# A change to a kernel

A Trainium2 kernel in raw Bass. Each change is traced through the code before it is run; then its result is given, and at the end why.

## The inputs

From the reference program:

~~~python
D_MODEL = 1024
BATCH = 1
SEQ = 1024
DEPTH = 1
DA_HEADS = 8
DA_HEAD_DIM = 64
DA_V_DIM = 2 * DA_HEAD_DIM
DA_QK_WIDTH = DA_HEADS * 2 * DA_HEAD_DIM
DA_WIDTH = DA_HEADS * DA_V_DIM
ROPE_DIM = DA_HEAD_DIM // 4
ROPE_THETA = 500000.0
Q_BLOCK = 128
ML_HEADS = 8
ML_QK_DIM = 64
ML_V_DIM = 128
ML_QK_WIDTH = ML_HEADS * ML_QK_DIM
ML_V_WIDTH = ML_HEADS * ML_V_DIM
CONV_WIDTH = 4
CHUNK = 64
N_BRANCH = 2
D_FF = 4 * D_MODEL
EPS = 1e-6
SPLIT_SIZES = (DA_QK_WIDTH, DA_QK_WIDTH, DA_WIDTH,
               ML_QK_WIDTH, ML_QK_WIDTH, ML_V_WIDTH, ML_HEADS, ML_HEADS, ML_V_WIDTH,
               N_BRANCH * D_MODEL)
D_IN = sum(SPLIT_SIZES)
kernel_name = "hybrid_diffattn_mlstm_gated_block"
_drawn_inputs = setup_inputs
def setup_inputs(seed: int = 0) -> dict:
    key = jax.random.key(seed)
    ks = jax.random.split(key, 20)
    f32 = jnp.float32
    nrm = lambda k, shape, scale: jax.random.normal(k, shape, f32) * scale
    x = jax.random.normal(ks[0], (BATCH, SEQ, D_MODEL), f32)
    positions = jnp.broadcast_to(jnp.arange(SEQ, dtype=jnp.int32), (BATCH, SEQ))
    gate_b_i = nrm(ks[1], (DEPTH, ML_HEADS), 0.1)
    gate_b_f = jnp.linspace(3.0, 6.0, ML_HEADS, dtype=f32)[None, :] + nrm(ks[2], (DEPTH, ML_HEADS), 0.1)
    return {
        "x": x,
        "positions": positions,
        "norm_mix_w": 1.0 + nrm(ks[3], (DEPTH, D_MODEL), 0.02),
        "w_in": nrm(ks[4], (DEPTH, D_MODEL, D_IN), D_MODEL ** -0.5),
        "ml_gate_b": jnp.concatenate([gate_b_i, gate_b_f], axis=-1),
        "conv_w": nrm(ks[5], (DEPTH, CONV_WIDTH, 2 * ML_QK_WIDTH), CONV_WIDTH ** -0.5),
        "conv_b": nrm(ks[6], (DEPTH, 2 * ML_QK_WIDTH), 0.01),
        "da_lambda": nrm(ks[7], (DEPTH, 4, DA_HEAD_DIM), 0.1),
        "da_subln_w": 1.0 + nrm(ks[8], (DEPTH, DA_V_DIM), 0.02),
        "ml_norm_w": 1.0 + nrm(ks[9], (DEPTH, ML_V_WIDTH), 0.02),
        "w_proj_a": nrm(ks[10], (DEPTH, DA_WIDTH, D_MODEL), DA_WIDTH ** -0.5),
        "w_proj_b": nrm(ks[11], (DEPTH, ML_V_WIDTH, D_MODEL), ML_V_WIDTH ** -0.5),
        "w_out": nrm(ks[12], (DEPTH, D_MODEL, D_MODEL), D_MODEL ** -0.5),
        "norm_ffn_w": 1.0 + nrm(ks[13], (DEPTH, D_MODEL), 0.02),
        "w_ff1": nrm(ks[14], (DEPTH, D_MODEL, D_FF), D_MODEL ** -0.5),
        "w_ff2": nrm(ks[15], (DEPTH, D_FF, D_MODEL), D_FF ** -0.5),
        "final_norm_w": 1.0 + nrm(ks[16], (D_MODEL,), 0.02),
    }
def setup_inputs(seed=0):
    import zlib
    import numpy as np
    out = dict(_drawn_inputs(seed))
    spreads = {}
    factors = {'norm_mix_w': 3.204,
     'conv_b': 36.667,
     'da_subln_w': 80.67,
     'ml_norm_w': 108.69,
     'norm_ffn_w': 12.223,
     'final_norm_w': 23.556}
    for name, (base, spread) in spreads.items():
        noise = np.random.default_rng([zlib.crc32(name.encode()), seed]).standard_normal(out[name].shape)
        drawn = base * np.exp(spread * noise) if base else spread * noise
        out[name] = __import__('jax').numpy.asarray(drawn.astype(out[name].dtype))
    for name, factor in factors.items():
        out[name] = (out[name] * factor).astype(out[name].dtype)
    return out
~~~

## The kernel

This version passes the check below. Parts that the changes do not touch are left out, as marked.

~~~python
from contextlib import ExitStack
import numpy as np
import concourse.bass as bass
from concourse import mybir
P = 128
F32 = mybir.dt.float32
F32R = mybir.dt.float32r
I32 = mybir.dt.int32
ALU = mybir.AluOpType
ACT = mybir.ActivationFunctionType
AX_X = mybir.AxisListType.X
D = 1024
S = 1024
KT = D // P
TT = S // P
HALF = S // 2
NH = 8
DK = 64
# ... lines 19 to 23 left out
SCALE = DK ** -0.5
# ... lines 25 to 29 left out
HB = 6
# ... lines 31 to 59 left out
def part_slots(quarters):
    at = [s for s, n in enumerate(quarters) for _ in range(n)]
# ... lines 62 to 85 left out
def build(nc, x, x_rows, x_halves, positions, in_blocks, in_if, columns, da_lambda,
# ... lines 87 to 89 left out
    proj_d = nc.dram_tensor("proj_d", (N_PA, P, S), F32, kind="Internal").ap()
# ... lines 91 to 96 left out
    with ExitStack() as ctx:
        def sb(name, shape, dt=F32, scope=ctx):
            return scope.enter_context(nc.sbuf_tensor(name, shape, dt))
# ... lines 100 to 130 left out
        identr = sb("identr", [P, P], F32R, heads)
        keep = sb("keep", [P, P], F32, heads)
        mask = sb("mask", [P, 3 * P], F32R, heads)
        cosT = sb("cosT", [P, S], F32, heads)
        sinT = sb("sinT", [P, S], F32, heads)
        inv = sb("inv", [P, 1], F32, heads)
        ckq = sb("ckq", [P, CONV - 1 + S], F32, heads)
        kqs = sb("kqs", [P, S], F32, heads)
        sg = sb("sg", [P, S], F32, heads)
        qpad = sb("qpad", [P, S], F32, heads)
        v1 = sb("v1", [P, TT, VW], F32, heads)
        cst = sb("cst", [P, TT, VW], F32, heads)
        with ExitStack() as sc:
            xt = [sb(f"xt{i}", [P, KT, HALF], F32, sc) for i in range(2)]
            xsq = [nc.alloc_sbuf_tensor_at(f"xsq{i}", [P, 2, HALF], F32, offset=home["pair"] + 4096 * i) for i in range(XC)]
            ss = sb("ss", [P, TT], F32, sc)
            rstd0 = sb("rstd0", [P, TT], F32, sc)
            wif = sb("wif", [P, KT, 16], F32, sc)
            wifh = sb("wifh", [P, KT, P], F32R, sc)
            wifl = sb("wifl", [P, KT, P], F32R, sc)
            lamt = sb("lamt", [P, 4 * DK], F32, sc)
            lams = sb("lams", [P, 4], F32, sc)
            irow = sb("irow", [NH, S], F32, sc)
            frow = sb("frow", [NH, S], F32, sc)
            erow = sb("erow", [NH, S], F32, sc)
            mrow = sb("mrow", [NH, S], F32, sc)
            brow = sb("brow", [NH, S], F32, sc)
            wrow = sb("wrow", [NH, S], F32, sc)
            mprev = sb("mprev", [NH, TT], F32, sc)
            carry = sb("carry", [NH, S], F32, sc)
            yrow = sb("yrow", [P, S], F32, sc)
            last = sb("last", [P, P], F32, sc)
        urow = erow
# ... lines 164 to 172 stand in the diff
            at3 = sb("at3", [P, HALF], F32, sc)
            ath = sb("ath", [P, TT, P], F32R, sc)
            atl = sb("atl", [P, TT, P], F32R, sc)
            oo = sb("oo", [P, TT, DV], F32, sc)
            otmp = sb("otmp", [P, DV], F32, sc)
            sqj = sb("sqj", [P, DV], F32, sc)
            mx = sb("mx", [P, 2], F32, sc)
            nb = sb("nb", [P, 2], F32, sc)
            rs = sb("rs", [P, TT, 2], F32, sc)
            rr = sb("rr", [P, TT, 2], F32, sc)
            cc = sb("cc", [P, 1], F32, sc)
            sso = sb("sso", [P, TT], F32, sc)
            t8 = sb("t8", [P, TT], F32, sc)
            rsc = sb("rsc", [P, TT], F32, sc)
            nd = sb("nd", [P, TT, VW], F32, sc)
            osig = sb("osig", [P, S], F32, sc)
            hk = sb("hk", [P, TT, 4], F32, sc)
            hd = sb("hd", [P, TT], F32, sc)
            hc = sb("hc", [P, CONV + 1], F32, sc)
            hw = sb("hw", [P, 1], F32, sc)
            warm = sb("warm", [P, 1], F32, sc)
            ssm = sb("ssm", [P, TT], F32, sc)
            d1 = sb("d1", [P, TT], F32, sc)
            d2 = sb("d2", [P, TT], F32, sc)
            rm = sb("rm", [P, TT], F32, sc)
        def at_late(i):
            return at3[:] if i % 2 else at[:, HALF:]
        ckw = ckq[:, CONV - 1:].rearrange("p (c n) -> p c n", c=TT)
        ee = qraw
# ... lines 202 to 222 left out
        qh = [over(f"qh{i}", b, o, quarter, F32R) for i, (b, o) in enumerate(slots[0])]
        ql = [over(f"ql{i}", b, o + 8, quarter, F32R) for i, (b, o) in enumerate(slots[0])]
        xh = [over(f"xh{i}", b, o, quarter, F32R) for i, (b, o) in enumerate(slots[1])]
        xl = [over(f"xl{i}", b, o + 8, quarter, F32R) for i, (b, o) in enumerate(slots[1])]
# ... lines 227 to 237 left out
        sp_ = ps("scores", [P, 2, S])
        tr = ps("tr", [P, 512])
        ob = ps("ob", [P, 512])
        sbank = sp_[:, :, :].rearrange("p c (b n) -> p (c b) n", b=2)
# ... lines 242 to 275 left out
        roped, qk_hi, qk_lo = sem("roped"), sem("qk_hi"), sem("qk_lo")
        v_hi, v_lo = sem("v_hi"), sem("v_lo")
        s_done, nb_ready, exp_done, a_done = sem("s_done"), sem("nb_ready"), sem("exp_done"), sem("a_done")
# ... lines 279 to 305 left out
        def _(sp):
# ... lines 307 to 316 left out
            def store_pair(h, j):
                to = proj_d[bass.ds(h * HB + 2, 2)].rearrange("a p n -> p a n")
                for i in range(2):
                    t = slice((2 * j + i) * 2 * P, (2 * j + i + 1) * 2 * P)
                    sp.wait_ge(ev_ready[i], h * HB + 2 + j + 1)
                    sp.dma_start(to[:, :, t], ev[i][:].rearrange("p (a n) -> p a n", a=2)).then_inc(st[i], 16)
# ... lines 323 to 330 left out
                return proj_d[bass.ds(h * HB + b, 1)].rearrange("a p n -> (a p) n")
            def turned_rows(to, src, s_in):
                for c in range(2):
                    for half in range(2):
                        a, b = c * DK + half * 8, c * DK + (1 - half) * 8
                        sp.dma_start(to[a:a + 8, :], src[b:b + 8, :]).then_inc(s_in, 16)
            def att_loads(h):
                if isinstance(h, int) and h == 0:
                    sp.wait_ge(init_done, 7)
                for i in range(2):
                    sp.wait_ge(st[i], 16 * (h * HB + 2))
                wait(sp, qi_ready, h)
                sp.dma_start(kraw[:], head_src(h, 1)).then_inc(k_in, 16)
                wait(sp, kt_done, h)
                turned_rows(kqs, head_src(h, 1), k_in)
                wait(sp, nd_done, h)
                sp.dma_start(qraw[:], head_src(h, 0)).then_inc(q_in, 16)
                wait(sp, kq_ready, h)
                turned_rows(sg, head_src(h, 0), q_in)
                for i in range(2):
                    sp.wait_ge(st[i], 16 * (h * HB + 4))
                sp.dma_start(pr[:, 0, :], head_src(h, 2)).then_inc(v_in, 16)
                sp.dma_start(v1[:, :, 0:DV], head_src(h, 3).rearrange("p (t n) -> p t n", t=TT)).then_inc(mv_in, 16)
            def ml_loads(h):
                for i in range(2):
                    sp.wait_ge(st[i], 16 * (h * HB + HB))
                wait(sp, kv_done, h)
                sp.dma_start(ckq[:, CONV - 1:], head_src(h, 4)).then_inc(kq_in, 16)
# ... lines 359 to 365 stand in the diff
                    row = src[bass.ds(h, 1), :].rearrange("a n -> (a n)").partition_broadcast(P)
                    sp.dma_start(buf[:], row).then_inc(s_in, 16)
            def stage_in(k, src):
                if k >= KT + 2:
                    sp.wait_ge(stgb_lo, k - KT - 1)
                sp.dma_start(stg[k % 2][:], src).then_inc(stg_in[k % 2], 16)
            def x_load(i, c):
                sp.dma_start(xt[i][:, 2 * c:2 * c + 2, :].rearrange("p k n -> p (k n)"),
                             x_halves[i][:, 2 * c * HALF:(2 * c + 2) * HALF]).then_inc(x_in[XC if i else c], 16)
            for c in range(XC):
                x_load(0, c)
            sp.dma_start(ident[:], c_ident).then_inc(ident_in, 16)
            sp.dma_start(cols[:], columns).then_inc(cols_in, 16)
            wload_head(0, 0)
            sp.dma_start(wif[:].rearrange("p k n -> p (k n)"), in_if).then_inc(wif_in, 16)
            for c in range(XC):
                x_load(1, c)
            sp.wait_ge(x_sums, 1)
            for t in range(4, TT):
                sp.dma_start(xsq[t - 4][:].rearrange("p a n -> p (a n)"), x[0, t * P:(t + 1) * P, :]).then_inc(x_in[TOKENS_ON[t - 4]], 16)
            sp.dma_start(lamt[:], da_lambda[0].rearrange("a b -> (a b)").partition_broadcast(P)).then_inc(c_in, 16)
            sp.dma_start(carry[:], c_carry).then_inc(c_in, 16)
            sp.dma_start(last[:], c_last).then_inc(c_in, 16)
            wload_head(0, 1)
            sp.dma_start(cosT[:].bitcast(I32), positions[0].partition_broadcast(P)).then_inc(c2_in, 16)
            sp.dma_start(inv[:], c_inv).then_inc(c2_in, 16)
            sp.dma_start(sg[:, 0:3 * P], c_mask).then_inc(c2_in, 16)
            sp.dma_start(keep[:], c_keep).then_inc(c2_in, 16)
# ... lines 394 to 510 left out
            def store_turned(made, u, b12):
                done, t = 16 * made + 4 * u, ring[u % 2]
                for j, (op, src, s_st) in enumerate(((O_T3, t[0], st_ring[u % 2]), (O_T1, b12, st_t1),
# ... lines 514 to 516 left out
            def wo_stores(i):
                k = WO_ORDER[i]
                for half in range(2):
                    t = slice(half * HALF, (half + 1) * HALF)
                    sp.wait_ge(res_done, 2 * i + half + 1)
                    sp.dma_start(h1_d[k, :, t], res[:, k, t]).then_inc(h1_st[h1_stored(i, half)[0]], 16)
            def scaled_stores(i):
# ... lines 524 to 527 left out
                else:
                    for half, (op, s_st) in enumerate(((O_B21, st_b21), (O_B22, st_b22))):
# ... lines 530 to 598 left out
        def _(pe):
            def unit(n, slot, half, mh, ml, before_k=None, quarter=None, low=None):
# ... lines 601 to 605 left out
                t = slice(half * HALF, (half + 1) * HALF)
# ... lines 607 to 614 left out
            def token_unit(h, k, quarter=None):
# ... lines 616 to 620 left out
                for q in range(4) if quarter is None else (quarter,):
                    j, first = divmod(q, 2)
                    t = slice((2 * (k - 4) + j) * P, (2 * (k - 4) + j + 1) * P)
                    to = gp[half][:, j * 2 * P:(j + 1) * 2 * P]
                    for kk in range(4 * first, 4 * first + 4):
                        pe.matmul(to, r1h[:, kk, t], whp[:, kk].rearrange("p a n -> p (a n)"), start=(kk == 0), stop=False)
                        pe.matmul(to, r1h[:, kk, t], wlp[:, kk].rearrange("p a n -> p (a n)"), start=False, stop=False)
                        mm = pe.matmul(to, r1l[:, kk, t], whp[:, kk].rearrange("p a n -> p (a n)"), start=False, stop=(kk == KT - 1))
# ... lines 629 to 647 left out
            def first_half(i):
                t = slice(i * HALF, (i + 1) * HALF)
# ... lines 650 to 669 left out
                x_sums_part(c)
            warm_up(1)
            pe.wait_ge(ident_in, 16)
            x_spread(0)
            warm_up(2)
            first_half(0)
            first_half(1)
            def head_unit(h, k, quarter=None):
                b = k // 2
                if b in (2, 3):
                    token_unit(h, k, quarter)
                else:
                    unit(h * HB + b, b % 2, k % 2, r1h, r1l, quarter=quarter, low=low_done(h, b))
            for k in range(2, 2 * HB):
                head_unit(0, k)
                if k == 7:
                    pe.wait_ge(pro_dve, 4)
                    for c in range(TT):
                        mm = pe.transpose(sbank[:, c // 4, (c % 4) * P:(c % 4 + 1) * P], yrow[:, c * P:(c + 1) * P], ident[:])
                    mm.then_inc(pro_pe, 1)
                if k == 8:
                    pe.wait_ge(pro_act, 4)
                    pe.matmul(sbank[:, 2, 0:TT * NH], last[:], tk[:, :, 1, :], start=True, stop=True).then_inc(pro_pe, 1)
            def attend(h, s):
                if s == 0 and isinstance(h, int) and h == 0:
                    pe.wait_ge(pro_act, 7)
                    pe.wait_ge(init_done, 7)
                def scores():
# ... lines 698 to 704 stand in the diff
                        width = (i + 1) * P if i % 4 == 2 else -(-(i + 1) // 2) * 2 * P
# ... lines 706 to 723 stand in the diff
                        pe.wait_ge(qp_ready, h + 1)
                        pe.wait_ge(exp_done, 2 * TT * (h + 1))
                        for c in range(TT):
                            ch = slice(c * P, (c + 1) * P)
                            mm = pe.matmul(sp_[:, 0, ch], kqs[:, ch], qpad[:, ch], start=True, stop=True)
                        mm.then_inc(st_done, 1)
                        for c in range(TT):
                            ch = slice(c * P, (c + 1) * P)
                            mm = pe.transpose(sp_[:, 1, ch], kqs[:, ch], ident[:])
                        mm.then_inc(kt_done, 1)
                    if s == 12:
                        pe.wait_ge(pt_done, 4 * h + 4)
                        pe.wait_ge(mv_in, 16 * h + 16)
                        for c in range(TT - 1):
                            mm = pe.matmul(nd_at(c), ckw[:, c, :], v1[:, c, :], start=True, stop=True)
                        mm.then_inc(kv_done, 1)
                def weighted(part):
                    i = s - 5
                    if not 0 <= i < TT or (part and i < 4):
                        return
                    if part == 0:
                        if i >= 4:
                            pe.wait_ge(a_lo, 12 * h + tr_index(i, True))
                            for j in range(4, i + 1):
                                mm = pe.transpose(tr[:, (j - 4) * P:(j - 3) * P], at_late(i)[:, (j - 4) * P:(j - 3) * P], ident[:])
                            mm.then_inc(tr_done, 1)
                        else:
# ... lines 751 to 758 left out
                    for j in range(4, i + 1) if part else range(min(4, i + 1)):
                        pe.matmul(ob[:, 0:2 * DV], ath[:, j, :], vs[:, j, :], start=(j == 0), stop=False)
                        mm = pe.matmul(ob[:, 0:2 * DV], atl[:, j, :], vs[:, j, :], start=False, stop=(j == i))
                    if part or i < 4:
# ... lines 763 to 783 left out
                if s == 13:
                    pe.wait_ge(c_done, h + 1)
                    pe.wait_ge(qi_ready, h + 1)
                    for c in range(TT):
                        ch = slice(c * P, (c + 1) * P)
# ... lines 789 to 793 left out
                    for i, bank in enumerate((tr, ob)):
# ... lines 795 to 797 left out
                if s == 15:
                    pe.wait_ge(hm_ready, h + 1)
                    pe.wait_ge(ot_out, 2 * h + 2)
                    for i, bank in enumerate((tr, ob)):
# ... lines 802 to 804 left out
            def head_round(h, att):
                for s in range(SLOTS):
                    for part in range(8 * HB):
                        if QUARTER_AT[part] == s:
                            head_unit(h, part // 4, part % 4)
# ... lines 810 to 836 left out
            def stage_unit(s, u, between=None):
# ... lines 838 to 853 left out
                for k in range(UN):
                    cols = slice(u * P, (u + 1) * P)
                    pe.matmul(bank, qh[s % 3][:, k, cols], xh[s % 3][:, k, :], start=first and k == 0, stop=False,
                              skip_group_check=True)
                    pe.matmul(bank, qh[s % 3][:, k, cols], xl[s % 3][:, k, :], start=False, stop=False,
                              skip_group_check=True)
                    mm = pe.matmul(bank, ql[s % 3][:, k, cols], xh[s % 3][:, k, :], start=False, stop=(k == UN - 1),
                                   skip_group_check=True)
# ... lines 862 to 894 left out
            def out_sums(bank, to, half, src):
                for t in range(4):
                    c = slice(t * P, (t + 1) * P) if src is not sq2 else slice((4 * half + t) * P, (4 * half + t + 1) * P)
                    mm = pe.matmul(bank[:, to + 4 * t:to + 4 * t + 4], src[:, c], ones[:, 0:4], start=True, stop=True)
# ... lines 899 to 932 left out
        def _(act):
            def split_hi(n, half_n, slot):
                act.wait_ge(w_loaded[slot], 16 * half_n + 16)
                wait(act, gemm_done, 2 * n - 2)
                act.activation(wh[slot][:], raw[slot][:], ACT.Copy).then_inc(w_hi, 1)
            def head_split(h, b):
# ... lines 939 to 942 left out
                act.activation(w_parts(b, b)[0], raw[slot][:], ACT.Copy).then_inc(w_hi, 1)
            def evac(n, half, pair=False):
                wait(act, st[half], 16 * n)
                act.wait_ge(gemm_done, 2 * n + half + 1)
                if pair:
                    act.activation(ev[half][:].rearrange("p (a t n) -> p t a n", a=2, t=2),
                                   gp[half][:].rearrange("p (t a n) -> p t a n", a=2, t=2), ACT.Copy).then_inc(gp_free, 1)
                else:
                    act.activation(ev[half][:], gp[half][:], ACT.Copy).then_inc(gp_free, 1)
# ... lines 952 to 966 left out
            for to, sums in ((rstd0[:, 0:3], sbank[:, 1:4, 0]), (rstd0[:, 3:4], gp[1][:, 0:1])):
                act.activation(to, sums, ACT.Sqrt, bias=eps[:, 0:1], scale=1.0 / D).then_inc(x_std, 1)
            act.wait_ge(wif_in, 16)
            act.activation(wifh[:, :, 0:NH], wif[:, :, 0:NH], ACT.Copy).then_inc(wif_h, 1)
            act.activation(wifh[:, :, 32:32 + NH], wif[:, :, NH:2 * NH], ACT.Copy).then_inc(wif_h, 1)
            for i in range(2):
                for k in range(KT):
                    act.wait_ge(x_scaled, KT * i + k + 1)
                    act.activation(r1h[:, k, i * HALF:(i + 1) * HALF], xt[i][:, k, :], ACT.Copy).then_inc(x_hi, 1)
# ... lines 976 to 982 left out
            def prologue_step(k):
                if k == 2:
                    act.wait_ge(pro_dve, 2)
                    act.activation(erow[:], erow[:], ACT.Exp).then_inc(pact, 1)
                    act.wait_ge(pact, 1)
                    act.activation(erow[:], erow[:], ACT.Ln, bias=1.0).then_inc(pro_act, 1)
                    act.wait_ge(pro_dve, 1)
                    act.activation(lams[:, 2:4], lams[:, 0:2], ACT.Exp).then_inc(pro_act, 1)
                if k == 7:
                    act.wait_ge(pro_dve, 4)
                    act.activation(wrow[:], yrow[32:32 + NH, :], ACT.Exp).then_inc(pro_act, 1)
                    act.wait_ge(pro_pe, 3)
                    src = sbank[:, 0:2, :].rearrange("p b (c q r) -> p (b c) q r", c=4, q=4)[:, :, :, 0:NH]
                    for q in range(4):
                        act.activation(tk[:, :, q, :], src[:, :, q, :], ACT.Copy if q == 0 else ACT.Exp).then_inc(
                            pro_act if q == 3 else pact, 1)
                if k == 8:
                    for i, tab in enumerate((sinT, cosT)):
                        act.wait_ge(pro_dve, 2 * i + 3)
                        act.activation(tab[:], tab[:], ACT.Sin).then_inc(pro_act, 1)
                if k == 9:
                    act.wait_ge(pro_pe, 4)
                    act.activation(dc[:], sbank[:, 2, 0:TT * NH].rearrange("p (c h) -> p c h", c=TT), ACT.Copy).then_inc(pro_act, 1)
                    act.wait_ge(pro_act, 7)
            for k in range(2 * HB):
                for b in {2: (2, 3), 6: (4,), 8: (5,), 10: (6,)}.get(k, ()):
                    head_split(0, b)
                evac(k // 2, k % 2, k // 2 in (2, 3))
                prologue_step(k)
            def attend(h, s, evac_units, splits=None, behind_k=None):
# ... lines 1013 to 1027 stand in the diff
                    act.wait_ge(tr_done, 12 * h + tr_index(i, second) + 1)
                    if not second:
                        wait(act, pv_done, TT * h + i)
                    j0, j1 = (4, i + 1) if second else (0, min(4, i + 1))
                    act.activation(ath[:, j0:j1, :], tr[:, 0:(j1 - j0) * P].rearrange("p (j n) -> p j n", n=P),
                                   ACT.Copy).then_inc(a_hi, 1)
                i = s - 5
                if 4 <= i < TT:
                    high(i, True)
                if splits:
                    splits()
                if 0 <= i < TT:
                    act.wait_ge(pv_done, TT * h + i + 1)
                    wait(act, sso_done, TT * h + i)
                    act.activation(otmp[:], ob[:, DV:2 * DV], ACT.Copy).then_inc(o_right, 1)
                if 0 <= s - 4 < TT:
                    high(s - 4, False)
                i = s - 5
                if 0 <= i < TT:
                    act.wait_ge(o_add, TT * h + i + 1)
                    act.activation(otmp[:], oo[:, i, :], ACT.Square, accum_out=sso[:, i:i + 1]).then_inc(sso_done, 1)
                i = s - 3
                if 0 <= i < TT:
                    act.wait_ge(nb_ready, TT * h + i + 1)
                    wait(act, a_done, TT * h + i)
                    for c in range(2):
                        act.activation(pr[:, c, 0:(i + 1) * P], sp_[:, c, 0:(i + 1) * P], ACT.Exp, bias=nb[:, c:c + 1],
                                       scale=SCALE, accum_out=rs[:, i, c:c + 1]).then_inc(exp_done, 1)
                if s in (5, 6):
# ... lines 1057 to 1059 left out
                    for c in range(4 * (s - 5), 4 * (s - 5) + 4):
                        ch = slice(c * P, (c + 1) * P)
# ... lines 1062 to 1067 left out
                if s == 9:
                    act.wait_ge(kq_ready, h + 1)
                    act.activation(qpad[0:DK, :], kqs[DK:P, :], ACT.Copy, scale=SCALE).then_inc(qp_ready, 1)
# ... lines 1071 to 1073 left out
                if s == 13:
                    act.wait_ge(nd_done, h + 1)
                    for b in range(3):
                        n = min(3, TT - 3 * b)
                        act.activation(nd[:, 3 * b:3 * b + n, :], sbank[:, b, 0:n * VW].rearrange("p (c n) -> p c n", n=VW),
                                       ACT.Copy).then_inc(nd_out, 1)
# ... lines 1080 to 1085 left out
                    for i in range(2):
                        act.wait_ge(ot_tr, 2 * h + i + 1)
                        act.activation(at[:, i * HALF:(i + 1) * HALF], (tr, ob)[i][:], ACT.Copy, scale=aw[:, 0:1]).then_inc(ot_out, 1)
# ... lines 1089 to 1123 left out
            def stage_hi(k):
                act.wait_ge(x_in[k], X_LOADED[k] + 16)
                act.activation(r2h[:, k, :], res[:, k, :], ACT.Copy).then_inc(stg_hi, 1)
            def stageb_hi(k):
                act.wait_ge(stg_in[k % 2], 16 * (k // 2 + 1))
                act.activation(r1h[:, k, :], stg[k % 2][:], ACT.Copy).then_inc(stg_hi, 1)
# ... lines 1130 to 1137 left out
            for j in range(2 * KT):
# ... lines 1139 to 1145 left out
                else:
                    for i in range(2):
                        k = j - KT
                        act.wait_ge(m_sum, 2 * k + i + 1)
                        act.activation(r2h[:, k, i * HALF:(i + 1) * HALF], ev[i][:], ACT.Copy).then_inc(m_hi, 1)
            def q_hi_part(s):
# ... lines 1152 to 1163 left out
                act.activation(qh[s % 3][:], quarter_of(s)[:], ACT.Copy).then_inc(p_hi, 1)
            def x_out_part(s):
                if s == 0:
                    act.wait_ge(xs_done, 13)
                    act.activation(xh[0][:], res[:, 0:UN, 0:HALF], ACT.Copy).then_inc(p_hi, 1)
                elif s == 1:
                    act.wait_ge(xs_done, 15)
                    act.activation(xh[1][:, 0:UN - 1, :], res[:, UN:KT - 1, 0:HALF], ACT.Copy)
                    act.activation(xh[1][:, UN - 1, :], xs7[:, 0:HALF], ACT.Copy).then_inc(p_hi, 1)
                else:
                    act.wait_ge(xq_in[s % 2], 16 * (s // 2))
                    act.activation(xh[s % 3][:], xraw[(s + 1) % 2][:], ACT.Copy).then_inc(p_hi, 1)
            def square(i, half):
                if i >= 2:
                    act.wait_ge(sq_used, 2 * (i - 2) + half + 1)
                k, t = WO_ORDER[i], slice(half * HALF, (half + 1) * HALF)
                act.wait_ge(res_done, 2 * i + half + 1)
                to = ut[half][:] if i else sqacc[:, t]
                act.activation(to, res[:, k, t], ACT.Square).then_inc(sq_ready, 1)
# ... lines 1183 to 1196 left out
            def copied(s, u, to):
                act.wait_ge(mm_done, UN * s + u + 1)
                act.activation(to, bank_a[u], ACT.Copy).then_inc(ev_a, 1)
# ... lines 1200 to 1203 left out
            def hidden(s):
                g, idx = divmod(s, NP)
                lo, hi = slice(0, HALF), slice(HALF, S)
                for u in ((0, 1) if idx == 0 else (2, 3) if idx == 1 else ()):
# ... lines 1208 to 1212 left out
                    copied(first, u, res[:, u, lo])
                for u in range(UN):
                    if idx == 2:
# ... lines 1216 to 1218 left out
                        copied(s, u, res[:, u, hi])
                for u in range(UN if idx == 2 and g < GROUPS else 0):
                    act.wait_ge(ev_b, 3 * UN * g + u + 1)
                    relu_square(3 * UN * g + u, res[:, u, lo])
                for u in range(UN):
                    if idx == 3:
# ... lines 1225 to 1228 left out
                        copied(s, u, res[:, UN + u, hi])
                    if idx == 4:
# ... lines 1231 to 1233 left out
                        t_ = res[:, UN + u, lo]
# ... lines 1235 to 1241 left out
                    if idx == 5 and g < GROUPS:
                        act.wait_ge(ev_b, 3 * UN * g + UN + u + 1)
                        relu_square(3 * UN * g + UN + u, res[:, UN + u, hi])
                    if idx == 6 and g < GROUPS:
                        act.wait_ge(ev_b, 3 * UN * g + 2 * UN + u + 1)
                        relu_square(3 * UN * g + 2 * UN + u, res[:, u, hi])
            def out_square(n, u, idx):
                k, half = {1: (u, 0), 4: (UN + u, 0), 5: (UN + u, 1), 6: (u, 1)}[idx]
                t = slice(half * HALF, (half + 1) * HALF)
# ... lines 1251 to 1265 left out
                act.activation(res[:, k, t], res[:, k, t], ACT.Copy, scale=nw[:, 1, k:k + 1]).then_inc(f_scaled, 1)
# ... lines 1267 to 1286 left out
            for t in range(4, TT):
                act.wait_ge(ft_tr, 8 + TAIL.index((t, 1)) + 1)
                act.activation(otok[t][:, HALF:], out_banks(t)[1], ACT.Copy, scale=rfin[:, t:t + 1]).then_inc(ft_act, 1)
        @block.vector
        def _(dve):
# ... lines 1292 to 1299 left out
            def x_low(n):
                i, k = divmod(n, KT)
                t = slice(i * HALF, (i + 1) * HALF)
                dve.wait_ge(x_hi, n + 1)
                dve.tensor_tensor(r1l[:, k, t], xt[i][:, k, :], r1h[:, k, t].bitcast(F32), ALU.subtract).then_inc(x_lo, 1)
            dve.memset(ckq[:, 0:CONV - 1], 0.0)
            dve.memset(qpad[DK:P, :], 0.0)
# ... lines 1307 to 1330 left out
            def table(tab, turns, shift):
# ... lines 1332 to 1334 left out
                for part in two_pi:
                    pro.link(dve.scalar_tensor_tensor(tab[:], turns, -part, src, ALU.mult, ALU.add))
# ... lines 1337 to 1340 left out
            dve.tensor_copy(identr[:], ident[:])
            pro.link(dve.tensor_copy(mask[:], sg[:, 0:3 * P]))
# ... lines 1343 to 1348 left out
            for i in range(2):
                t = slice(i * HALF, (i + 1) * HALF)
# ... lines 1351 to 1356 left out
            pro.link(dve.scalar_tensor_tensor(frow[:], frow[:], 0.0, erow[:], ALU.min, ALU.subtract))
# ... lines 1358 to 1361 left out
            pro.link(dve.tensor_tensor(urow[:], brow[:], mrow[:], ALU.subtract))
            pro.link(dve.tensor_tensor(irow[:], irow[:], brow[:], ALU.subtract))
# ... lines 1364 to 1366 left out
            dve.tensor_tensor(y3[32:32 + NH], c3(urow), mprev[:, :].unsqueeze(2).broadcast_to([NH, TT, P]), ALU.add)
            dve.tensor_tensor(y3[64:64 + NH], c3(irow), c3(urow)[:, :, P - 1:P].broadcast_to([NH, TT, P]), ALU.add)
            dve.tensor_scalar(yrow[96:96 + NH, :], mrow[:], -1.0, None, ALU.mult).then_inc(pro_dve, 1)
            table(cosT, sg[:], 0.25)
            dve.wait_ge(pro_act, 2)
            pro.link(dve.tensor_tensor(lams[:, 0:1], lams[:, 3:4], lams[:, 2:3], ALU.subtract))
            pro.link(dve.tensor_scalar(neglam[:], lams[:, 0:1], -LAMBDA_INIT, None, ALU.add))
            pro.link(dve.tensor_scalar(aw[:], aw[:], 1.0 - LAMBDA_INIT, None, ALU.mult))
            dve.wait_ge(pro_act, 7)
            dve.wait_ge(uw_st, 32)
            dve.sem_inc(init_done, 2)
            chain = Chain(dve, dve_chain)
            def weight_low(h, b):
                dve.wait_ge(w_hi, h * HB + b + 1)
                hi, lo = w_parts(b, b)
                dve.tensor_tensor(lo, raw[b % 2][:], hi.bitcast(F32), ALU.subtract).then_inc(w_low, 1)
            def states(h, first, end):
                for c in range(first, end):
                    if c == 0:
                        dve.wait_ge(kv_done, h + 1)
                        m = dve.tensor_copy(cst[0:DK, 1, :], nd_at(0)[0:DK])
                    else:
                        m = dve.scalar_tensor_tensor(cst[0:DK, c + 1, :], cst[0:DK, c, :], hd[0:DK, c:c + 1],
                                                     nd_at(c)[0:DK], ALU.mult, ALU.add)
                    if c < TT - 2:
                        chain.link(m)
                    else:
                        m.then_inc(c_done, 1)
# ... lines 1395 to 1417 stand in the diff
                def low(i, second):
                    dve.wait_ge(a_hi, 12 * h + tr_index(i, second) + 1)
                    j0, j1 = (4, i + 1) if second else (0, min(4, i + 1))
                    dve.tensor_tensor(atl[:, j0:j1, :], tr[:, 0:(j1 - j0) * P].rearrange("p (j n) -> p j n", n=P),
                                      ath[:, j0:j1, :].bitcast(F32), ALU.subtract).then_inc(a_lo, 1)
                i = s - 5
                if 0 <= i < TT:
                    if i >= 4:
                        low(i, True)
                    if s == 12:
                        states(h, 0, 3)
                    dve.wait_ge(o_right, TT * h + i + 1)
                    dve.tensor_tensor(oo[:, i, :], ob[:, 0:DV], otmp[:], ALU.add).then_inc(o_add, 1)
                if 0 <= s - 4 < TT:
                    low(s - 4, False)
                i = s - 3
                if 0 <= i < TT:
                    for c in range(2):
                        dve.wait_ge(s_done, 2 * (TT * h + i) + c + 1)
                        m = dve.tensor_reduce(mx[:, c:c + 1], sp_[:, c, 0:(i + 1) * P], AX_X, ALU.max)
                    chain.link(m)
                    dve.tensor_scalar(nb[:], mx[:], -SCALE, None, ALU.mult).then_inc(nb_ready, 1)
                    if lows and i == 0:
                        weight_low(h + 1, 2)
                if 0 <= i < TT:
                    if i == 0:
                        wait(dve, oa_st, 16 * h)
                    dve.wait_ge(exp_done, 2 * (TT * h + i) + 2)
# ... lines 1446 to 1451 left out
                    if i >= 4:
                        if i >= 6:
                            dve.wait_ge(tr_done, 12 * h + tr_index(i - 2, True) + 1)
                        late = slice(HALF, (i + 1) * P)
# ... lines 1456 to 1478 left out
                if s == 11:
                    dve.wait_ge(st_done, h + 1)
                    dve.wait_ge(e_sel, h + 1)
                    for i in range(2):
                        t = slice(i * HALF, (i + 1) * HALF)
                        dve.tensor_tensor(ee[:, t], sp_[:, 0, t], ee[:, t], ALU.mult).then_inc(pt_done, 1)
                    dve.wait_ge(kt_done, h + 1)
                    for i in range(2):
                        t = slice(4 * i, 4 * i + 4)
# ... lines 1488 to 1519 left out
                if s == 15:
                    dve.wait_ge(sg_ready, 2 * h + 2)
                    for i in range(2):
                        t = slice(i * HALF, (i + 1) * HALF)
# ... lines 1524 to 1534 left out
            for k in range(KT):
                dve.wait_ge(stg_hi, k + 1)
                dve.tensor_tensor(r2l[:, k, :], res[:, k, :], r2h[:, k, :].bitcast(F32), ALU.subtract).then_inc(stg_lo, 1)
            for j in range(2 * KT):
                n = N_PA + j
                for i in range(2):
                    k = j % KT
                    t = slice(i * HALF, (i + 1) * HALF)
# ... lines 1543 to 1559 left out
            def wo_sum(i, half):
                k, n = WO_ORDER[i], N_WO + i
                t = slice(half * HALF, (half + 1) * HALF)
# ... lines 1563 to 1567 left out
            def scaled(i, half):
                k, t = WO_ORDER[i], slice(half * HALF, (half + 1) * HALF)
# ... lines 1570 to 1577 left out
            def turned(made, u, b21, b22):
# ... lines 1579 to 1581 left out
                dve.tensor_tensor(t[0][:], b22, b12, ALU.subtract).then_inc(t_done, 1)
                dve.tensor_tensor(b12, b12, b11, ALU.subtract).then_inc(t_done, 1)
                dve.wait_ge(t_done, done + 2)
                dve.tensor_tensor(t[1][:], b22, b12, ALU.subtract).then_inc(t_done, 1)
                dve.wait_ge(t_done, done + 3)
                dve.tensor_tensor(t[2][:], b21, t[1][:], ALU.subtract).then_inc(t_done, 1)
# ... lines 1588 to 1590 left out
            def x_lo_part(s):
                dve.wait_ge(p_hi, 2 * s + 2)
                if s == 0:
                    dve.tensor_tensor(xl[0][:], res[:, 0:UN, 0:HALF], xh[0][:].bitcast(F32), ALU.subtract).then_inc(p_lo, 1)
                elif s == 1:
                    dve.tensor_tensor(xl[1][:, 0:UN - 1, :], res[:, UN:KT - 1, 0:HALF], xh[1][:, 0:UN - 1, :].bitcast(F32),
                                      ALU.subtract)
                    dve.tensor_tensor(xl[1][:, UN - 1, :], xs7[:, 0:HALF], xh[1][:, UN - 1, :].bitcast(F32),
                                      ALU.subtract).then_inc(p_lo, 1)
                else:
                    dve.tensor_tensor(xl[s % 3][:], xraw[(s + 1) % 2][:], xh[s % 3][:].bitcast(F32), ALU.subtract).then_inc(p_lo, 1)
            def q_lo_part(s):
                dve.wait_ge(p_hi, 2 * s + 1)
                dve.tensor_tensor(ql[s % 3][:], quarter_of(s)[:], qh[s % 3][:].bitcast(F32), ALU.subtract).then_inc(p_lo, 1)
# ... lines 1605 to 1611 left out
            def weight_sum(g, j):
# ... lines 1613 to 1618 left out
                if j == 2:
# ... lines 1620 to 1622 left out
                    dve.tensor_tensor(s2b[:], s1b[:], rq[0][:], ALU.subtract).then_inc(q_sum, 1)
                if j == 3:
                    dve.tensor_tensor(rq[2][:], rq[0][:], rq[2][:], ALU.subtract).then_inc(q_sum, 1)
                if j == 4:
# ... lines 1627 to 1630 left out
                    dve.tensor_tensor(s2b[:], rq[1][:], (s2b if g else xraw0)[:], ALU.subtract).then_inc(q_sum, 1)
            def d_sums():
                for half in range(2):
                    t = slice(half * HALF, (half + 1) * HALF)
# ... lines 1635 to 1643 left out
            def add_bank(s, u):
# ... lines 1645 to 1647 left out
                to = res[:, k, half * HALF:(half + 1) * HALF]
                wait(dve, h1_added, min(max(s - H1_FROM, 0), KT))
                if idx in (1, 5, 6):
                    dve.wait_ge(ev_a, 4 * UN * g + UN * {1: 0, 5: 2, 6: 1}[idx] + u + 1)
                    dve.tensor_tensor(to, bank_b[u], to, ALU.add).then_inc(ev_b, 1)
                else:
# ... lines 1654 to 1657 left out
                    dve.tensor_tensor(to, bank_a[u], to, ALU.add).then_inc(ev_a, 1)
# ... lines 1659 to 1694 left out
            def first_sum():
# ... lines 1696 to 1700 left out
                dve.tensor_tensor(xraw0[:], xraw0[:], rq[0][:], ALU.subtract).then_inc(q_sum, 1)
# ... lines 1702 to 1788 left out
        def _(pool):
            def split_lo(n, slot):
                pool.wait_ge(w_hi, n + 1)
                pool.tensor_tensor(wl[slot][:], raw[slot][:], wh[slot][:].bitcast(F32), ALU.subtract).then_inc(w_split, 1)
            def head_split(h, b):
                pool.wait_ge(w_hi, h * HB + b + 1)
                hi, lo = w_parts(b, b)
                pool.tensor_tensor(lo, raw[b % 2][:], hi.bitcast(F32), ALU.subtract).then_inc(w_split, 1)
# ... lines 1797 to 1800 left out
            pool.tensor_tensor(wifl[:, :, 0:NH], wif[:, :, 0:NH], wifh[:, :, 0:NH].bitcast(F32), ALU.subtract)
            pool.tensor_tensor(wifl[:, :, 32:32 + NH], wif[:, :, NH:2 * NH], wifh[:, :, 32:32 + NH].bitcast(F32),
                               ALU.subtract).then_inc(wif_l, 1)
# ... lines 1804 to 1809 left out
            def attend(h, s):
# ... lines 1811 to 1819 left out
                if s == 12:
                    pool.wait_ge(st_done, h + 1)
                    pool.wait_ge(i_in, 16 * h + 16)
                    pool.tensor_tensor(qpad[0:DK, :], qpad[0:DK, :], kraw[0:DK, :], ALU.mult).then_inc(qi_ready, 1)
# ... lines 1824 to 1844 left out
            def stage_lo(k, hi, lo):
                pool.wait_ge(stg_hi, k + 1)
                pool.tensor_tensor(lo[:, k % KT, :], stg[k % 2][:], hi[:, k % KT, :].bitcast(F32), ALU.subtract).then_inc(stgb_lo, 1)
            for j in range(2 * KT):
# ... lines 1849 to 1852 left out
                else:
                    for i in range(2):
                        k = j - KT
                        t = slice(i * HALF, (i + 1) * HALF)
                        pool.wait_ge(m_hi, 2 * k + i + 1)
                        pool.tensor_tensor(r2l[:, k, t], ev[i][:], r2h[:, k, t].bitcast(F32), ALU.subtract).then_inc(m_lo, 1)
# ... lines 1859 to 1886 left out
def shape_constants():
    inv = (500000.0 ** (-np.arange(0, 16, 2, dtype=np.float32) / 16)).astype(np.float32)
    col = np.zeros((P, 1), np.float32)
    for base in (0, DK):
        col[base:base + 8, 0] = -inv
        col[base + 8:base + 16, 0] = inv
    mask = np.zeros((P, 3 * P), np.float32)
    mask[:, P:2 * P][np.arange(P)[None, :] > np.arange(P)[:, None]] = NEG
# ... lines 1895 to 1899 left out
    return {"c_ident": np.eye(P, dtype=np.float32), "c_inv": col, "c_mask": mask,
            "c_last": last, "c_carry": carry, "c_keep": keep}
def blocks(w, firsts):
    rows = w.reshape(KT, P, w.shape[1])
    return np.stack([rows[:, :, f:f + P].transpose(1, 0, 2).reshape(P, KT * P) for f in firsts])
def layout(x, positions, norm_mix_w, w_in, ml_gate_b, conv_w, conv_b, da_lambda, da_subln_w,
           ml_norm_w, w_proj_a, w_proj_b, w_out, norm_ffn_w, w_ff1, w_ff2, final_norm_w):
    w = np.asarray(w_in)[0]
    heads = np.concatenate([w[:, f + h * n:f + (h + 1) * n] for h in range(NH) for f, n in (
        (OFF_Q, P), (OFF_K, P), (OFF_V, P), (OFF_MV, P), (OFF_MK, DK), (OFF_MQ, DK), (OFF_O, P))], axis=1)
    w_gate = w[:, OFF_G:OFF_G + 16 * P]
    columns = np.zeros((P, N_COLS), np.float32)
    columns[:, 0:KT] = np.asarray(norm_ffn_w)[0].reshape(KT, P).T
    columns[:, KT:2 * KT] = np.asarray(final_norm_w).reshape(KT, P).T
    for j in range(CONV + 1):
        taps = np.asarray(conv_w)[0, j] if j < CONV else np.asarray(conv_b)[0]
        at = slice(2 * KT + j * NH, 2 * KT + (j + 1) * NH)
        columns[0:DK, at] = taps[NH * DK:].reshape(NH, DK).T
        columns[DK:P, at] = taps[0:NH * DK].reshape(NH, DK).T
# ... lines 1919 to 1924 left out
    rows = np.asarray(x)[0].T.reshape(KT, P, S)
    f1 = np.asarray(w_ff1)[0].reshape(2, UN, P, GROUPS, 2, Q).transpose(3, 4, 0, 2, 1, 5)
    f2 = np.asarray(w_ff2)[0].reshape(GROUPS, 2, UN, P, 2, Q).transpose(0, 4, 1, 3, 2, 5)
    return {
        "x": np.asarray(x), "x_rows": rows, "x_halves": rows.reshape(KT, P, 2, HALF).transpose(2, 1, 0, 3).reshape(2, P, KT * HALF),
# ... lines 1930 to 1949 left out
~~~

## The check

Each version is built for the chip and then run in the instruction-level simulator with its race detector on. The run must end, and the outputs must be finite and agree with the reference within bounds. A version can fail by a data race, a semaphore race, a deadlock, NaN or inf, wrong values, a read of memory that it has not written, or a refusal by the build. The simulator fills memory that was never written with NaN and refuses most reads of bytes that still belong to an earlier tile.

## Change 1, to the kernel above

~~~diff
--- before.py
+++ after.py
@@ -164,9 +164,10 @@
         with heads, ExitStack() as sc:
             qraw = sb("qraw", [P, S], F32, sc)
             kraw = sb("kraw", [P, S], F32, sc)
-            qs = sb("qs", [P, 2, S], F32R, sc)
-            ka = sb("ka", [P, 2, S], F32R, sc)
-            kb = sb("kb", [P, 2, S], F32R, sc)
+            qhi = sb("qhi", [P, S], F32R, sc)
+            qlo = sb("qlo", [P, S], F32R, sc)
+            khi = sb("khi", [P, S], F32R, sc)
+            klo = sb("klo", [P, S], F32R, sc)
             vs = sb("vs", [P, TT, 2 * DV], F32R, sc)
             pr = sb("pr", [P, 2, S], F32, sc)
             at = sb("at", [P, S], F32, sc)
@@ -359,7 +360,7 @@
                 wait(sp, ob_st, 16 * h)
                 sp.dma_start(osig[:], head_src(h, 5)).then_inc(o_in, 16)
             def row_loads(h):
-                sp.wait_ge(qk_lo, 6 * h + 6)
+                sp.wait_ge(qk_lo, 2 * h + 2)
                 if isinstance(h, int) and h == 0:
                     sp.wait_ge(uw_st, 32)
                 for buf, src, s_in in ((qraw, u_d, u_in), (kraw, inter_d, i_in)):
@@ -698,7 +699,7 @@
                     i = s - 3
                     if 0 <= i < TT:
                         if i == 0:
-                            pe.wait_ge(qk_lo, 6 * h + 6)
+                            pe.wait_ge(qk_lo, 2 * h + 2)
                             wait(pe, nd_out, 3 * h)
                         else:
                             pe.wait_ge(exp_done, 2 * (TT * h + i))
@@ -706,18 +707,23 @@
                         edges = [(0, width)] if width <= 512 else [(0, 512), (512, width)]
                         m0 = width - 2 * P
                         moff = 0 if width == (i + 1) * P else P
-                        for c in range(2):
-                            for lo, hi in edges:
-                                diag = lo <= m0 < hi
-                                q = qs[:, c, i * P:(i + 1) * P]
-                                if diag:
-                                    pe.matmul(sp_[:, c, m0:m0 + 2 * P], identr[:], mask[:, moff:moff + 2 * P],
-                                              start=True, stop=False, skip_group_check=True)
-                                pe.matmul(sp_[:, c, lo:hi], q, ka[:, c, lo:hi], start=not diag, stop=False,
-                                          skip_group_check=True)
-                                mm = pe.matmul(sp_[:, c, lo:hi], q, kb[:, c, lo:hi], start=False, stop=True,
-                                               skip_group_check=True)
-                            mm.then_inc(s_done, 1)
+                        rows = [slice(c * DK, (c + 1) * DK) for c in range(2)]
+                        at_q = slice(i * P, (i + 1) * P)
+                        for lo, hi in edges:
+                            diag = lo <= m0 < hi
+                            if diag:
+                                for turn in range(2):
+                                    for part in range(2):
+                                        c = part ^ turn
+                                        pe.matmul(sp_[:, c, m0:m0 + 2 * P], identr[rows[part], :],
+                                                  mask[rows[part], moff:moff + 2 * P], start=(turn == 0), stop=False,
+                                                  skip_group_check=True)
+                            for n, (q, k) in enumerate(((qhi, khi), (qlo, khi), (qhi, klo))):
+                                for c in range(2):
+                                    mm = pe.matmul(sp_[:, c, lo:hi], q[rows[c], at_q], k[rows[c], lo:hi],
+                                                   start=(n == 0 and not diag), stop=(n == 2), skip_group_check=True)
+                                    if n == 2 and hi == width:
+                                        mm.then_inc(s_done, 1)
                 def ml_products():
                     if s == 11:
                         pe.wait_ge(kq_ready, h + 1)
@@ -1013,15 +1019,11 @@
                 if s == 0:
                     act.activation(warm[:], eps[:, 0:1], ACT.Exp)
                     evac_units()
-                    for c, (x_, to) in enumerate(((kraw, ka), (qraw, qs))):
+                    for c, (x_, to) in enumerate(((kraw, khi), (qraw, qhi))):
                         act.wait_ge(roped, 2 * h + c + 1)
-                        act.activation(to[0:DK, 0, :], x_[0:DK, :], ACT.Copy).then_inc(qk_hi, 1)
-                        act.activation(to[DK:P, 1, :], x_[DK:P, :], ACT.Copy).then_inc(qk_hi, 1)
-                        if c == 0:
-                            act.activation(kb[DK:P, 0, :], x_[0:DK, :], ACT.Copy).then_inc(qk_hi, 1)
-                            act.activation(kb[0:DK, 1, :], x_[DK:P, :], ACT.Copy).then_inc(qk_hi, 1)
-                            if behind_k:
-                                behind_k()
+                        act.activation(to[:], x_[:], ACT.Copy).then_inc(qk_hi, 1)
+                        if c == 0 and behind_k:
+                            behind_k()
                     act.wait_ge(v_in, 16 * h + 16)
                     act.activation(vs[:, :, 0:DV], pr[:, 0, :].rearrange("p (t n) -> p t n", t=TT), ACT.Copy).then_inc(v_hi, 1)
                 def high(i, second):
@@ -1395,23 +1397,19 @@
             def attend(h, s, lows=True):
                 if s == 0:
                     chain.start(h * DVE_HEAD)
-                    def low_parts(c, x_, to):
-                        dve.wait_ge(qk_hi, 6 * h + 4 * c + 2)
-                        dve.tensor_tensor(to[DK:P, 0, :], x_[0:DK, :], to[0:DK, 0, :].bitcast(F32), ALU.subtract).then_inc(qk_lo, 1)
-                        dve.tensor_tensor(to[0:DK, 1, :], x_[DK:P, :], to[DK:P, 1, :].bitcast(F32), ALU.subtract).then_inc(qk_lo, 1)
+                    def low_part(c, x_, hi, lo):
+                        dve.wait_ge(qk_hi, 2 * h + c + 1)
+                        dve.tensor_tensor(lo[:], x_[:], hi[:].bitcast(F32), ALU.subtract).then_inc(qk_lo, 1)
                     for x_, turned, s_in in ((kraw, kqs, k_in), (qraw, sg, q_in)):
                         dve.wait_ge(s_in, 16 * 5 * (h + 1))
                         dve.tensor_tensor(turned[:], turned[:], sinT[:], ALU.mult)
                         chain.link(dve.tensor_tensor(x_[:], x_[:], cosT[:], ALU.mult))
                         if x_ is qraw:
-                            low_parts(0, kraw, ka)
+                            low_part(0, kraw, khi, klo)
                         dve.tensor_tensor(x_[:], x_[:], turned[:], ALU.add).then_inc(roped, 1)
                         if lows and x_ is kraw:
                             weight_low(h + 1, 1)
-                    dve.wait_ge(qk_hi, 6 * h + 4)
-                    dve.tensor_tensor(kb[0:DK, 0, :], kraw[0:DK, :], kb[DK:P, 0, :].bitcast(F32), ALU.subtract).then_inc(qk_lo, 1)
-                    dve.tensor_tensor(kb[DK:P, 1, :], kraw[DK:P, :], kb[0:DK, 1, :].bitcast(F32), ALU.subtract).then_inc(qk_lo, 1)
-                    low_parts(1, qraw, qs)
+                    low_part(1, qraw, qhi, qlo)
                     dve.wait_ge(v_hi, h + 1)
                     dve.tensor_tensor(vs[:, :, DV:2 * DV], pr[:, 0, :].rearrange("p (t n) -> p t n", t=TT),
                                       vs[:, :, 0:DV].bitcast(F32), ALU.subtract).then_inc(v_lo, 1)
~~~

### Trace

1. The hunks in order.
- Allocation: `qs`, `ka`, `kb` ([P, 2, S]) give way to `qhi`, `qlo`, `khi`, `klo` ([P, S], F32R).
- `row_loads`: the `qk_lo` wait goes from `6 * h + 6` to `2 * h + 2`.
- `scores`: the same change on TensorE.
- Score matmuls: K = 64 on `rows[0]` = 0:64 and `rows[1]` = 64:128; four mask matmuls, three products per `c`; PSUM `sp_`, semaphore `s_done`.
- ScalarE: one full-height Copy each into `khi`, `qhi`; `qk_hi` +2 a head.
- VectorE: `low_part` writes `klo`, `qlo`; `qk_lo` +2 a head; the `kb` block and its wait `qk_hi >= 6 * h + 4` go.

2. Space. Three tensors of 8 KiB per partition become four of 4 KiB: 24 KiB falls to 16 KiB. Later tensors of the scope move down 8 KiB; the offsets of the `over(...)` aliases are in lines left out.

3. Semaphore counts. ScalarE increments `qk_hi` for `khi`, then `qhi`. `low_part` waits `2 * h + c + 1`: 1 and 2 for h = 0, 9 and 10 for h = 4, 15 and 16 for h = 7. VectorE increments `qk_lo` for `klo`, then `qlo`, and both waiters want `2 * h + 2`: 2, 10, 16. Each semaphore has a single producer among the printed lines, so each wait has one meaning. The removed wait guarded only the `kb` reads.

4. A cycle between ScalarE and VectorE? VectorE issues the `kraw` add (`roped` 1), the `qraw` multiplies, `low_part(0)` (needs `qk_hi` 1, which needs `roped` 1), the `qraw` add (`roped` 2), then `low_part(1)` (needs `qk_hi` 2, which needs `roped` 2). Every wait points to an increment issued earlier, so nothing circles.

5. Writers before readers. `khi[:]` and `qhi[:]` are written whole by ScalarE, `klo[:]` and `qlo[:]` whole by VectorE, all as F32R outputs under their own names. TensorE first reads them behind `pe.wait_ge(qk_lo, 2 * h + 2)`, which implies `qk_hi >= 2 * h + 2`. `row_loads` overwrites `qraw` and `kraw` behind the same wait, after their last readers. The next head's overwrite of `khi`: VectorE waits `s_done` up to `2 * (TT * h + 7) + 2` before it raises the next `roped`, and ScalarE's Copy waits on `roped`. `klo` and `qlo` follow behind `qk_hi`. That `s_done` value comes from the last score matmul of the head, and the Trainium skill's page "TensorE: Matmul & The Clock Gate" states that matmuls start and end in program order. Both SBUF inputs of `low_part` start at partition 0.

6. Values. The old code stacked hi and lo to K = 128; the new one sums qhi·khi + qlo·khi + qhi·klo over the 64 rows of map `c`. At most the lo·lo product is lost, a second-order term, and `token_unit` uses the same three terms. For the mask, `identr[0:64, :]` transposed times `mask[0:64]` yields mask rows 0–63 and zeros on partitions 64–127; part 1 yields the reverse. Each `c` gets both parts, so the sum is the whole mask.

7. Banks. `sp_` is [P, 2, 1024] fp32: c = 0 holds `sbank` 0 and 1, c = 1 holds 2 and 3.
- i = 0: width 256, m0 0, moff 128, edge (0, 256) with diag; banks 0 and 2.
- i = 2: width 384, m0 128, moff 0.
- i = 4: width 768, m0 512; edge (0, 512) without diag, edge (512, 768) with diag in banks 1 and 3.
- i = 7: width 1024, m0 768, diag on the second edge.

Every mask window lies inside one bank.

8. Written-bits. Turn 0 carries `start=True` once per bank: part 0 on c = 0, part 1 on c = 1. M is 128, so all four quadrants are cleared and the 256 mask columns set. Turn 1 adds onto set bits. The n = 0 product has `start=False` under diag: it adds on the mask columns and overwrites where bits are clear, for i = 2 on columns 0:128. Without diag, n = 0 starts each bank. No second start lands in an open bank, and the sums come out as intended.

9. `s_done`. It is incremented at `n == 2 and hi == width`, for c = 0 then c = 1: two per i, matching `2 * (TT * h + i) + c + 1`. After the first increment VectorE reads banks 0–1 while TensorE's remaining matmul writes bank 2 or 3; the banks are disjoint.

10. Row tiles in the products. c = 0 always takes operands from partitions 0:64 and c = 1 from 64:128, and `lhsT` and `rhs` start on the same partition, a legal tile position. The two row tiles write different banks. Within the products no bank sees both tiles.

11. Row tiles in the mask matmuls. With `c = part ^ turn`, for i = 0:
- turn 0, part 0: rows 0:64 into bank 0;
- turn 0, part 1: rows 64:128 into bank 2;
- turn 1, part 0: rows 0:64 into bank 2;
- turn 1, part 1: rows 64:128 into bank 0;
- n = 0, c = 0: rows 0:64 into bank 0;
- n = 0, c = 1: rows 64:128 into bank 2.

The second and third matmuls are neighbours, use different row tiles and write `sp_[:, 1, 0:256]` on all 128 partitions. The fourth and fifth do the same on `sp_[:, 0, 0:256]`. Is anything between them? None of the four mask matmuls has a `then_inc`, and no `pe.wait_ge` stands in these loops. Does program order suffice? Step 5 used it for completion, but the same page shows matmuls of different row groups starting about 4 ns apart and running together. The Trainium skill's page "PSUM — Partial Sum Buffer" states that different row tiles may not use one bank at the same time, that software has to synchronise them, and that such writes collide or give wrong sums. The old mask matmul was one K = 128 instruction over `identr[:]`, so the pair is new. It is an unordered PSUM bank conflict, first at h = 0, s = 3.

12. Weighing. Space shrinks, the operands are legal by the printed lines, counts agree, no cycle forms, and flags and values are right if the matmuls ran one after another. The one fault found is that of step 11; it is in the program on every schedule and is met at the first score tile of the first head, before any output exists. The forecast is a data race on a `scores` bank between the split mask matmuls. The remaining doubt is whether the detector treats two TensorE writes from different row tiles as unordered; if it does not, the version passes.

Verdict before the run: it fails with a data race (chance of passing: 33 in 100).

### Result

The version failed with a data race.

~~~text
PsumBankConflict: PSUM bank conflict (core 0): PE WRITE(scores) and the earlier PE WRITE(scores) both use PSUM bank 4, partitions 0-31, and nothing orders them: the earlier instruction is PE instruction #552 and engine PE is only synchronized with PE instructions through #520. PSUM collision: two Tensor Engine matmuls from different row tiles (stationary operands at SBUF partitions 64 and 0, tiling mode 64x128) write the same PSUM bank quadrant (partitions 0-127 and 0-127) without ordering. The PE array runs different row tiles of one tiling mode concurrently; on trn2 this is NRT error 1004 (PSUM_COLLISION) at 4 or more fp32 columns per matmul and silently wrong sums at 1-2 columns.
Prior Instruction I-2048 :  PE Matmult out=[dt.float32@scores_set+1024:[[2048, 128], [1, 256]]] in=[dt.float32r@mask_set+24704:[[384, 64], [1, 256]], dt.float32r@identr_set+8192:[[128, 64], [1, 128]]] start_tensor_calc=True stop_tensor_calc=False tile_size=(64, 128) tile_position=(64, 0) 
Current Instruction I-2049 :  PE Matmult out=[dt.float32@scores_set+1024:[[2048, 128], [1, 256]]] in=[dt.float32r@mask_set+128:[[384, 64], [1, 256]], dt.float32r@identr_set:[[128, 64], [1, 128]]] start_tensor_calc=False stop_tensor_calc=False tile_size=(64, 128) tile_position=(0, 0) 
~~~

## Trying a fix

Step 11 of the trace found this fault. I-2048 (operands at partition 64) and I-2049 (at partition 0) are its second and third mask matmuls, both into `sp_[:, 1, 0:256]`, bank 4. A repair needs one row tile per mask write; full-height `identr[:]` also removes the fourth/fifth pair.

~~~diff
--- before.py
+++ after.py
@@ -713,10 +713,7 @@
                             diag = lo <= m0 < hi
                             if diag:
-                                for turn in range(2):
-                                    for part in range(2):
-                                        c = part ^ turn
-                                        pe.matmul(sp_[:, c, m0:m0 + 2 * P], identr[rows[part], :],
-                                                  mask[rows[part], moff:moff + 2 * P], start=(turn == 0), stop=False,
-                                                  skip_group_check=True)
+                                for c in range(2):
+                                    pe.matmul(sp_[:, c, m0:m0 + 2 * P], identr[:], mask[:, moff:moff + 2 * P],
+                                              start=True, stop=False, skip_group_check=True)
                             for n, (q, k) in enumerate(((qhi, khi), (qlo, khi), (qhi, klo))):
                                 for c in range(2):
~~~

Each map gets one K = 128 mask matmul, which sets the same bits and adds the whole mask. The products stay split: rows 0:64 write only the `c = 0` banks and rows 64:128 only the `c = 1` banks. Counts and space do not change. The new risk is the switch from full-height to 64-row tiling inside one bank, which the message's words "of one tiling mode" leave out of the conflict. A fault in left-out lines could still show; passing is likely. Chance of passing: 87 in 100.

The patched version passed the check.

The run confirms that the reported conflict is gone and that counts, values and the switch from full-height to 64-row matmuls pass the check; the patched version was not run on a chip. The patch cures the fault and adds no wait. The try said that a repair needs one row tile per mask write; that is one repair, and a completion wait between writes of different row tiles into one bank would be another. It gives up only the 64-row split of the mask matmuls. The products stay split, and the printed lines show no other place to mend.

## Why change 1 failed

The rule is in the message and in the Trainium skill's page "PSUM — Partial Sum Buffer", which agree: different row tiles of one tiling mode run concurrently and must not write one bank quadrant unordered. At 256 columns a chip would raise error 1004, so the harm is real. Before the change, one matmul over `identr[:]` wrote each mask. A full-height mask matmul followed by 64-row products in one bank remains open on a chip.

The trace in hindsight. Step 11 holds and decided the case by listing the matmuls in issue order with their rows and banks. The result settles the doubt of step 12: the detector does treat two TensorE writes from different row tiles of one tiling mode into one bank quadrant as unordered. The second pair of step 11 (fourth mask matmul against the first product on c = 0) was not reported, since the run stopped earlier; the patched version lacks it, because the 64-row mask matmuls are gone. The patched version keeps the products, counts and allocation of steps 2–6, 9 and 10. Step 2 left the `over(...)` offsets to left-out lines.

To carry over. When a K = 128 matmul is split into 64-row matmuls, list them in issue order with operand start partition and output bank. Two writes from different row tiles of one tiling mode into one bank quadrant need a wait or an explicit drain between them, because program order on TensorE does not keep them apart. Where the work allows it, give each bank to one row tile, as the products do, or keep the matmul at full height, as the patched mask does.
